# A change to a kernel

A Trainium2 kernel in Tile. Each change is traced through the code before it is run; then its result is given, and at the end why.

## The inputs

From the reference program:

~~~python
D_MODEL = 1024
BATCH = 1
SEQ = 1024
DEPTH = 1
CHUNK = 64
Q_BLOCK = 128
MLA_WIDTH = D_MODEL // 2
MLA_V_DIM = 64
MLA_HEADS = MLA_WIDTH // MLA_V_DIM
MLA_QK_NOPE = 64
MLA_QK_ROPE = 32
MLA_Q_RANK = D_MODEL // 4
MLA_KV_RANK = D_MODEL // 8
ROPE_THETA = 10000.0
GDN_WIDTH = D_MODEL // 4
GDN_HEAD_DIM = 64
GDN_HEADS = GDN_WIDTH // GDN_HEAD_DIM
GDN_CONV = 4
POOL_WIDTH = D_MODEL - MLA_WIDTH - GDN_WIDTH
POOL_WINDOWS = (2, 4, 8, 16)
POOL_GROUPS = 4
POOL_GROUP_DIM = POOL_WIDTH // POOL_GROUPS
MIX_WIDTH = MLA_WIDTH + GDN_WIDTH + POOL_WIDTH
IN_SIZES = (MLA_Q_RANK, MLA_KV_RANK, MLA_QK_ROPE, GDN_WIDTH, GDN_WIDTH, GDN_WIDTH, GDN_WIDTH, GDN_HEADS, GDN_HEADS, POOL_WIDTH)
IN_PROJ_DIM = sum(IN_SIZES)
N_GROUPS = 4
EXPERTS_PER_GROUP = 8
N_EXPERTS = N_GROUPS * EXPERTS_PER_GROUP
TOP_K = 2
EXPERT_FF = D_MODEL // 4
MOE_BLOCK = 128
DEEPNORM_ALPHA = (2 * DEPTH) ** 0.25
DEEPNORM_BETA = (8 * DEPTH) ** -0.25
LN_EPS = 1e-5
RMS_EPS = 1e-6
F32 = jnp.float32
def setup_inputs(seed=0):
    out = dict(first_inputs(seed))
    for name, value in second_inputs(seed + 1).items():
        if name != "x":
            out[name + "_2"] = value
    return out
def setup_inputs(seed=0):
    import zlib
    import numpy as np
    out = dict(_drawn_inputs(seed))
    spreads = {}
    factors = {'mla_q_norm': 8.0,
     'mla_kv_norm': 6.065,
     'gdn_out_norm': 3.46,
     'pool_scale': 3.654,
     'router_b_group': 8.0,
     'router_b_expert': 8.0,
     'ffn1_norm_2': 2.93,
     'mix_norm_2': 4.642,
     'na_rpb_2': 8.0,
     'ssm_lam_re_2': 64.0,
     'ssm_lam_im_2': 18.203,
     'ssm_log_dt_2': 18.929,
     'ssm_b_re_2': 35.968,
     'ssm_b_im_2': 37.375,
     'ssm_c_re_2': 35.597,
     'ssm_c_im_2': 35.936,
     'ssm_glu_b_2': 64.0,
     'ffn2_norm_2': 3.345,
     'ple_norm_2': 51.744}
    for name, (base, spread) in spreads.items():
        noise = np.random.default_rng([zlib.crc32(name.encode()), seed]).standard_normal(out[name].shape)
        drawn = base * np.exp(spread * noise) if base else spread * noise
        out[name] = __import__('jax').numpy.asarray(drawn.astype(out[name].dtype))
    for name, factor in factors.items():
        out[name] = (out[name] * factor).astype(out[name].dtype)
    return out
~~~

## The kernel

This version passes the check below. Parts that the changes do not touch are left out, as marked.

~~~python
import itertools
import math
from contextlib import ExitStack
import numpy as np
import concourse.bass as bass
import concourse.tile as tile
from concourse import mybir
from concourse._compat import with_exitstack
import concourse._compat as _compat
def _quiet(msg, *args, **kwargs):
    pass
_compat.warn_once_per_call_stack = _quiet
_compat.log.warn_once_per_call_stack = _quiet
F32 = mybir.dt.float32
F32R = mybir.dt.float32r
BF16 = mybir.dt.bfloat16
I32 = mybir.dt.int32
AF = mybir.ActivationFunctionType
ALU = mybir.AluOpType
AX = mybir.AxisListType
PSUM = bass.MemoryType.PSUM
DRAM = bass.MemoryType.DRAM
D = 1024
T = 1024
NH = 512
HEADS = 8
NEG = -1.0e30
ALPHA = 2.0 ** 0.25
CAP = 104
LN_EPS = 1e-5
RMS_EPS = 1e-6
# ... lines 32 to 34 left out
    same = (p[:, None] // 64) == (p[None, :] // 64)
# ... lines 36 to 86 left out
VEC = {}
def _vec(name, width):
    VEC[name] = (sum(w for _, w in VEC.values()), width)
# ... lines 90 to 93 left out
NVEC = sum(w for _, w in VEC.values())
# ... lines 95 to 99 left out
    def put(name, a):
        s, w = VEC[name]
        v[:, s:s + w] = a
# ... lines 103 to 197 left out
def kernel_body(ctx: ExitStack, tc: tile.TileContext, I, C, out, taps=None, stop=99):
    nc = tc.nc
    taps = taps or {}
    sb = ctx.enter_context(tc.tile_pool(name="sb", bufs=1))
    pp = ctx.enter_context(tc.tile_pool(name="pp", bufs=1, space=PSUM))
    dr = ctx.enter_context(tc.tile_pool(name="dr", bufs=1, space=DRAM))
    def unit(tag, bufs):
        return lambda name="u", dt=F32: sb.tile([128, NH], dt, name=name, tag=tag, bufs=bufs)
    tA, tB, tC, tD, tE, tW = (unit(n, k) for n, k in (("A", 26), ("B", 16), ("C", 8), ("D", 10), ("E", 8), ("W", 12)))
    def raw(name="raw", cols=1024):
        return sb.tile([128, cols], F32, name=name, tag="raw", bufs=3)
    def tmp(name="tmp"):
        return sb.tile([128, NH], F32, name=name, tag="tmp", bufs=4)
    def tmpG(name="tmpG"):
        return sb.tile([128, NH], F32, name=name, tag="tmpG", bufs=2)
    def sub(name, cols=1024):
        return sb.tile([128, cols], F32, name=name, tag="sub", bufs=2)
    def bank(tag, bufs):
        return lambda name="b": pp.tile([128, NH], F32, name=name, tag=tag, bufs=bufs)
    bkA, bkP, bkB = bank("bA", 3), bank("bP", 3), bank("bB", 2)
    def small(cols, name, dt=F32, bufs=2):
        return sb.tile([128, cols], dt, name=name, tag=f"s_{name}", bufs=bufs)
    def const(cols, name, dt=F32):
        return sb.tile([128, cols], dt, name=name)
    def late(cols, name):
        return sb.tile([128, cols], F32, name=name, tag="late", bufs=2)
    def tap(name, dst, src):
        if name in taps:
            nc.sync.dma_start(dst(taps[name]), src)
# ... lines 227 to 229 left out
    ident, strict, lowerT, before, run64, tot0, tot1, ropesel = (s[:, i * 128:(i + 1) * 128] for s in (sq, sq1) for i in range(4))
    ones = const(128, "ones")
    nc.vector.memset(ones, 1.0)
    def vec(name, j, w=1):
        s = VEC[name][0]
        return vecs[:, s + j:s + j + w]
    half = lambda h: slice(h * NH, (h + 1) * NH)
    def hilo(hi, lo, src):
        nc.scalar.copy(hi, src)
        return nc.vector.tensor_sub(lo, src, hi.bitcast(F32)).ins
    def parts(hi, lo):
        return lambda a, n: (hi[:, a:a + n], lo[:, a:a + n])
    def mm3(ps, wh, wl, xh, xl, s, e, pin=False):
        i = nc.tensor.matmul(ps, wh, xh, start=s, stop=False)
        if pin:
            tc.keep_in_program_order(i)
        nc.tensor.matmul(ps, wh, xl, start=False, stop=False)
        nc.tensor.matmul(ps, wl, xh, start=False, stop=e)
    class W2:
        def __init__(self, src, cols, alloc=None, eng=None, stage=None, pin=False, scale=None, later=False):
            r = (stage or raw)("raw")
            i = (eng or nc.sync).dma_start(r[:, :cols], src)
            if pin:
                tc.keep_in_program_order(i)
            self.parts, self.todo = [], (r, cols, alloc, scale)
            if not later:
                self.split()
        def split(self):
            r, cols, alloc, scale = self.todo
            for s in range(0, cols, NH):
                n = min(NH, cols - s)
                hi, lo = (alloc or tW)("wh", F32R), (alloc or tW)("wl", F32R)
                if scale:
                    nc.gpsimd.tensor_mul(r[:, s:s + n], r[:, s:s + n], scale[s // NH])
                hilo(hi[:, :n], lo[:, :n], r[:, s:s + n])
                self.parts.append((hi, lo))
        def __call__(self, a, n):
            hi, lo = self.parts[a // NH]
            a %= NH
            return hi[:, a:a + n], lo[:, a:a + n]
    def rstd_rows(ps_ms, n, dim, eps):
        x = small(n, f"rx{n}", bufs=2)
        nc.vector.tensor_scalar(x, ps_ms, 1.0 / dim, eps, op0=ALU.mult, op1=ALU.add)
        return inverse_root(x, n)
    def inverse_root(x, n, s=None, r=None):
        s = small(n, f"rs{n}", bufs=2) if s is None else s
        nc.scalar.activation(s, x, AF.Sqrt)
        r = small(n, f"rr{n}", bufs=2) if r is None else r
        nc.vector.reciprocal(r, s)
        nc.vector.tensor_mul(s, r, r)
        nc.vector.tensor_mul(s, s, x)
        nc.vector.tensor_scalar(s, s, -0.5, 1.5, op0=ALU.mult, op1=ALU.add)
        nc.vector.tensor_mul(r, r, s)
        return r
    def sum_squares(srcs, bank, eng=nc.vector):
        acc = tmp("acc")
        for i, s in enumerate(srcs):
            if i == 0:
                nc.scalar.activation(acc, s, AF.Square)
            else:
                t = tmp("sqt")
                nc.scalar.activation(t, s, AF.Square)
                eng.tensor_add(acc, acc, t)
        for j in range(4):
            nc.tensor.matmul(bank[:, j:j + 1], acc[:, j * 128:(j + 1) * 128], ones[:, 0:1], start=True, stop=True)
    def bcast_rows(cols, bank):
        for j in range(4):
            nc.tensor.matmul(bank[:, j * 128:(j + 1) * 128], cols[:, j:j + 1].to_broadcast([128, 128]), ident,
                             start=True, stop=True)
# ... lines 299 to 325 left out
    def load(k):
        xk, wr_ = (tB("xk"), tB("xk")), tB("wk")
        for h in range(2):
            queue(xk[h], I["xT"][k * 128:(k + 1) * 128, half(h)])
        queue(wr_[:, 0:384], I["w_in_k"][k])
        return xk, wr_
# ... lines 332 to 340 left out
        wh, wl = tW("wkh", F32R), tW("wkl", F32R)
# ... lines 342 to 355 left out
    def proj_fm(j, h, w):
        b = bkA()
        for k in range(8):
            mm3(b, *w(k * 128, 128), *hT[k, h], k == 0, k == 7)
        return b
    def w_in_tile(j):
        return W2(I["w_in_fm"][j].rearrange("p k f -> p (k f)"), 1024)
    for i, s in enumerate((sq, sq1)):
        nc.scalar.dma_start(s, C["sq"][:, 4 * i:4 * i + 4].rearrange("p a b -> p (a b)"))
    modrows = dr.tile([4, 1024], F32, name="modrows")
# ... lines 366 to 383 left out
        def finish():
            b = bkB()
            nc.tensor.matmul(b[0:1, :], ones[:, 0:1], acc, start=True, stop=True)
            nc.vector.scalar_tensor_tensor(bm[0:1, :], b[0:1, :], 0.0 if i == 1 else 1.0, bm[0:1, :], op0=ALU.add, op1=ALU.add)
            nc.sync.dma_start(modrows[i:i + 1, half(h)], bm[0:1, :])
        return finish
    def mod_run():
        for i in range(4):
            for h in range(2):
                f = mod_rows(i, h)
                yield
                f()
        yield
# ... lines 397 to 453 left out
    def gate_sums():
        b = bkB()
        for i, m in enumerate((run64, tot0, tot1)):
            nc.tensor.matmul(b[:, i * 32:(i + 1) * 32], m, gg, start=True, stop=True)
        nc.vector.tensor_copy(gc, b[:, 0:32])
        nc.scalar.activation(egc, gc, AF.Exp)
        for r, i in ((slice(0, 64), 1), (slice(64, 128), 2)):
            nc.vector.tensor_sub(kds[r], b[r, i * 32:(i + 1) * 32], gc[r])
        nc.scalar.activation(kds, kds, AF.Exp)
        nc.scalar.activation(egl0, b[:, 32:64], AF.Exp)
        nc.scalar.activation(egl1, b[:, 64:96], AF.Exp)
        nc.vector.tensor_mul(bge, beta, egc)
# ... lines 466 to 489 left out
    d_blk = dr.tile([3, 128, 1024], F32, name="d_blk")
    d_qk = dr.tile([8, 128, NH], F32, name="d_qk")
    d_kq = dr.tile([8, 128, NH], F32, name="d_kq")
    Am, kb = {}, {}
    def chunk_matrices(t):
        al = tB if t < 4 else tA
# ... lines 496 to 511 left out
        E, X = al("E"), al("X")
# ... lines 513 to 555 left out
    def step():
        for f in itertools.islice(side, 1):
            f()
    yT = dr.tile([D, T], F32, name="yT")
    def store_yT(row, h, ps, scale=None, alloc=tmp):
        y = alloc("yo")
        if scale is None:
            nc.scalar.copy(y, ps)
        else:
            nc.scalar.mul(y, ps, scale)
        nc.sync.dma_start(yT[row * 128:(row + 1) * 128, half(h)], y)
        tap("yT", lambda a: a[row * 128:(row + 1) * 128, half(h)], y)
# ... lines 568 to 602 left out
    def pool_mix(j):
        for h in range(2):
            b = bkA()
            nc.tensor.matmul(b, mixes[j][0], mixes[j][1][:, half(h)], start=True, stop=True)
            store_yT(6 + j, h, b, vec("pool_scale", j))
# ... lines 608 to 667 left out
        t_ = tmp("cn")
# ... lines 669 to 680 left out
        hi, lo = ckn[t // 4]
        s = slice((t % 4) * 128, (t % 4 + 1) * 128)
        wh, wl = wv(0, 512)
# ... lines 684 to 693 left out
        t_ = tmpG("fs")
# ... lines 695 to 733 left out
    S, S_ = {}, late(512, "S")
# ... lines 735 to 777 left out
    def state_norm():
        for i in range(4):
            s_ = tmpG("sq")
            nc.scalar.activation(s_, oo[i], AF.Square)
            nc.vector.tensor_reduce(so[:, i * 8:(i + 1) * 8], h8(s_), axis=AX.X, op=ALU.add)
        ro = rstd_rows(so, 32, 64.0, RMS_EPS)
        for i in range(4):
            nc.vector.tensor_mul(h8(oo[i]), h8(oo[i]), ro[:, i * 8:(i + 1) * 8, None].to_broadcast([128, 8, 64]))
            (nc.gpsimd, nc.vector)[i % 2].tensor_mul(oo[i], oo[i], zs[i])
    def state_out():
        for h in range(2):
            for j in range(2):
                b = bkB()
                for t in range(4):
                    nc.tensor.transpose(b[:, t * 128:(t + 1) * 128],
                                        oo[2 * h + t // 2][:, (t % 2) * 256 + j * 128:(t % 2) * 256 + (j + 1) * 128], ident)
                hi, lo = tA("yh", F32R), tA("yl", F32R)
                hilo(hi, lo, b)
                yt[4 + j, h] = parts(hi, lo)
                if "yT" in taps:
                    store_yT(4 + j, h, b, alloc=tmpG)
    def brow(src, i, alloc, eng=None):
        a = [alloc("row") for _ in range(2)]
        for h in range(2):
            (eng or nc.scalar).dma_start(a[h], src[i:i + 1, half(h)].to_broadcast([128, NH]))
        return a
    xr1 = [dr.tile([T, NH], F32, name=f"xr1{n}") for n in range(2)]
    gt1, w_half = [], {}
    def wo_load(n):
        if n == 0:
            gt1.extend(brow(modrows, 0, tA))
            for k in (6, 7):
                for h in range(2):
                    yt[k, h] = W2(yT[k * 128:(k + 1) * 128, half(h)], NH, tA, stage=sub)
        w_half[n] = [W2(I["w_out"][k * 128:(k + 1) * 128, half(n)], NH, tB, stage=sub, scale=gt1[n:]) for k in range(4, 8)]
    def wo_first(n, t):
        x_ = tmpG("x_")
        nc.sync.dma_start(x_, I["x"][t * 128:(t + 1) * 128, half(n)])
        b = bkB()
        for k in range(4):
            mm3(b, *yt[4 + k, t // 4]((t % 4) * 128, 128), *w_half[n][k](0, NH), k == 0, k == 3)
        nc.vector.scalar_tensor_tensor(x_, x_, ALPHA, b, op0=ALU.mult, op1=ALU.add)
        nc.sync.dma_start(xr1[n][t * 128:(t + 1) * 128, :], x_)
# ... lines 821 to 825 left out
    SPLIT = {1: [1], 2: [2], 3: [3], 4: [4], 5: [3, 2], 6: [3, 3], 7: [4, 3], 8: [4, 4]}
    ym, hq, P_, PT, cur = {}, {}, {}, {}, {}
    def head_in(hd):
        w = W2(I["w_qk"][hd], 320)
        qT, kT = {}, {}
        for h in range(2):
            b = bkA()
            for j in range(2):
                mm3(b, *w(j * 128, 128), *cqn[j, h], j == 0, j == 1)
            t_ = tmp("q")
            nc.vector.tensor_mul(t_, b, RT[h])
            qT[h] = (tD("qh", F32R), tD("ql", F32R))
            hilo(*qT[h], t_)
            b = bkA()
            mm3(b[0:64, :], *w(256, 64), *ckn[h], True, True)
            kT[h] = kr[hd % 2, h]
            hilo(kT[h][0][0:64, :], kT[h][1][0:64, :], b[0:64, :])
        hq[hd] = qT, kT, small(8, "rsum")
    def scores(hd, qb):
# ... lines 845 to 848 left out
        for n in SPLIT[qb + 1]:
            b = bkA("sc")
            c = 0
            while c < n:
                kk = k0 + c
                m = min(n - c, 4 - kk % 4)
                kh, kl = (a[:, (kk % 4) * 128:(kk % 4 + m) * 128] for a in kT[kk // 4])
                mm3(b[:, c * 128:(c + m) * 128], qh, ql, kh, kl, True, kk + m < qb + 1)
                c += m
            k0 += n
            banks.append((b, n))
        b, n = banks[-1]
        nc.tensor.matmul(b[:, n * 128 - 64:n * 128], mrow[0:1, 0:128], mrow[0:1, 128:192], start=False, stop=True)
# ... lines 862 to 869 left out
        P = []
        for i, (b, n) in enumerate(banks):
            p_ = tE("P")
            nc.scalar.activation(p_[:, 0:n * 128], b[:, 0:n * 128], AF.Exp, bias=nb, scale=scale, accum_out=sm[:, i:i + 1])
            P.append((p_, n))
        if len(banks) == 2:
            nc.vector.tensor_add(sm[:, 0:1], sm[:, 0:1], sm[:, 1:2])
        nc.vector.reciprocal(rsum[:, qb:qb + 1], sm[:, 0:1])
        P_[hd, qb] = P
    def turn(hd, qb):
        o = []
        for i, (p_, n) in enumerate(P_.pop((hd, qb))):
            b = bkP("pt")
            for c in range(n):
                nc.tensor.transpose(b[:, c * 128:(c + 1) * 128], p_[:, c * 128:(c + 1) * 128], ident)
            pt = tmp("PT")
            if (qb + i) % 2:
                nc.scalar.copy(pt[:, 0:n * 128], b[:, 0:n * 128])
            else:
                nc.vector.tensor_copy(pt[:, 0:n * 128], b[:, 0:n * 128])
            o += [pt[:, c * 128:(c + 1) * 128] for c in range(n)]
        PT[hd, qb] = o
    def weigh(hd, qb):
        for kk, pt in enumerate(PT.pop((hd, qb))):
            nc.tensor.matmul(cur["bo"][:, qb * 64:(qb + 1) * 64], pt, vt[kk][:, hd * 64:(hd + 1) * 64], start=kk == 0, stop=kk == qb)
    def head_out(hd):
        bo, rsum = cur["bo"], hq.pop(hd)[2]
        if hd % 2 == 0:
            cur["ym"] = [tE("ym") for h in range(2)]
# ... lines 899 to 903 left out
        if hd % 2 == 1:
            for h in range(2):
# ... lines 906 to 908 left out
                if hd > 3:
                    al = tB if hd < 7 else tD
                    hi, lo = al("yh", F32R), al("yl", F32R)
                    hilo(hi, lo, b)
                    yt[hd // 2, h] = parts(hi, lo)
                if hd < 4 or "yT" in taps:
                    store_yT(hd // 2, h, b)
    between = {39: state_norm, 47: state_out, 41: lambda: wo_load(0), 51: lambda: wo_load(1)}
    firsts = [(n, t) for n in range(2) for t in range(8)]
    order = [(hd, qb) for hd in range(8) for qb in (7, 0, 6, 1, 5, 2, 4, 3)]
    LEAD, TURN = 2, 1
# ... lines 920 to 942 left out
    if stop <= 2:
        return
    wo = [W2(I["w_out"][k * 128:(k + 1) * 128, :], 1024, (tW, tW, tW, tC)[k], scale=gt1) for k in range(4)]
    for i in range(10, 16):
        wo_first(*firsts[i])
    lg, lb, sc2, sh2 = brow(I["rows"], 4, tE), brow(I["rows"], 5, tE), brow(modrows, 2, tE), brow(modrows, 1, tE)
    for n in range(2):
# ... lines 950 to 954 left out
        nc.scalar.mul(lb[n], lb[n], ALPHA)
    wr = late(288, "wr")
    nc.scalar.dma_start(wr, I["w_router"].rearrange("p k c -> p (k c)"))
    br = const(36, "br")
    nc.scalar.dma_start(br, I["b_router"][0:1, :].to_broadcast([128, 36]))
# ... lines 960 to 962 left out
    h2d = [dr.tile([T, NH], F32, name=f"h2d{n}") for n in range(2)]
    r1d = [dr.tile([T, NH], F32, name=f"r1d{n}") for n in range(2)]
    bl = bkB("bl")
    def wo_last(t):
        xr = raw("xr")
        for n in range(2):
            nc.sync.dma_start(xr[:, half(n)], xr1[n][t * 128:(t + 1) * 128, :])
        st, mv, nm = small(12, "st"), small(2, "mv"), small(1, "nm")
        for n in range(2):
            b = bkA()
            for k in range(4):
                mm3(b, *yt[k, t // 4]((t % 4) * 128, 128), *wo[k](n * NH, NH), k == 0, k == 3)
            nc.vector.tensor_add(xr[:, half(n)], xr[:, half(n)], b)
            nc.vector.bn_stats(st[:, n * 6:(n + 1) * 6], xr[:, half(n)])
        nc.vector.bn_aggr(mv, st.rearrange("p (h c) -> p h c", h=2))
        rs = rstd_rows(mv[:, 1:2], 1, 1.0, LN_EPS)
        nc.vector.scalar_tensor_tensor(nm, mv[:, 0:1], -1.0, rs, op0=ALU.mult, op1=ALU.mult)
        h2 = [tD("h2") for _ in range(2)]
        for n in range(2):
            x = tD("x1")
            nc.scalar.activation(x, xr[:, half(n)], AF.Identity, bias=nm, scale=rs)
            nc.vector.tensor_mul(h2[n], x, sc2[n])
            nc.vector.tensor_add(h2[n], h2[n], sh2[n])
            nc.sync.dma_start(h2d[n][t * 128:(t + 1) * 128, :], h2[n])
            nc.gpsimd.tensor_mul(x, x, lg[n])
            nc.gpsimd.tensor_add(x, x, lb[n])
            nc.sync.dma_start(r1d[n][t * 128:(t + 1) * 128, :], x)
            tap("x1", lambda a: a[t * 128:(t + 1) * 128, half(n)], x)
        return h2
    def router(t, h2):
        for h in range(2):
            b = bkP()
            for k in range(4):
                nc.tensor.transpose(b[:, k * 128:(k + 1) * 128], h2[h][:, k * 128:(k + 1) * 128], ident)
            hT_ = tmp("h2T")
            nc.scalar.copy(hT_, b)
            for k in range(4):
                kk = 4 * h + k
                nc.tensor.matmul(bl[:, t * 36:(t + 1) * 36], hT_[:, k * 128:(k + 1) * 128], wr[:, kk * 36:(kk + 1) * 36],
                                 start=kk == 0, stop=kk == 7)
    def load_weights(e, part, down=None, lo=tA, wide=None):
        ws = []
        for name in part:
            src = I["moe_w_" + name][bass.ds(e * 128, 128), :]
            if name != "down":
                w = [tA("wr") for _ in range(4)]
            else:
                w = wide() if wide else [t_[:, half(i)] for t_ in (raw("wr"), sub("wr")) for i in range(2)]
            for i in range(4):
                tc.keep_in_program_order(nc.sync.dma_start(w[i], src[:, half(i)]))
            ws.append((w, (tB, tB) if name == "gate" else (tB, lo) if name == "up" else (down or tW,) * 2))
        return ws
    def split_weights(ws, eng=None):
        o = []
        for w, (ah, al) in ws:
            hi, lo = [], []
            for i in range(4):
                hi.append(ah("wh", F32R))
                lo.append(al("wl", F32R))
                nc.scalar.copy(hi[i], w[i])
                (eng or (nc.gpsimd if i == 3 else nc.vector)).tensor_sub(lo[i], w[i], hi[i].bitcast(F32))
            o.append(lambda a, n, hi=hi, lo=lo: (hi[a // NH][:, a % NH:a % NH + n], lo[a // NH][:, a % NH:a % NH + n]))
        return o
    loaded, gathered = {}, {}
    LO0 = tD
    def expert_loads(e, part=("gate", "up", "down")):
        if e < 32:
            loaded[e] = loaded.get(e, []) + load_weights(e, part, None, LO0 if e == 0 else tA, wide3 if e == 3 else None)
    def wide3():
        r = raw("wr")
        return [r[:, half(i)] for i in range(2)] + [tmpG("wr") for _ in range(2)]
    last = None
    for t in range(8):
        h2 = wo_last(t)
        if last:
            router(*last)
        last = t, h2
        if t in (1, 3):
            expert_loads(t // 2, ("gate", "up"))
    early = {0: split_weights(loaded[0], nc.gpsimd)}
    router(*last)
    for e in range(2):
        expert_loads(e, ("down",))
    expert_loads(2)
    expert_loads(3)
    if stop <= 3:
        return
    pages, room = [], [0]
    def ctile(name, cols, dt=F32):
        if dt != F32:
            return const(cols, name, dt)
        if room[0] < cols:
            pages.append(tE("page"))
            room[0] = NH
        room[0] -= cols
        return pages[-1][:, NH - room[0] - cols:NH - room[0]]
    v3 = lambda a, n: a.rearrange("p (t c) -> p t c", t=8)
    V = nc.vector
    L = ctile("L", 288)
    V.tensor_add(v3(L, 36), v3(bl[:, 0:288], 36), br[:, None, :].to_broadcast([128, 8, 36]))
    L3 = v3(L, 36)
    def first_max(z, n, name):
        m, d, o, q = ctile(name + "m", 8), ctile(name + "d", 8 * n), ctile(name + "o", 8 * n), ctile(name + "q", 8)
        V.tensor_reduce(m, z, axis=AX.X, op=ALU.max)
        V.tensor_sub(v3(d, n), z, m[:, :, None].to_broadcast([128, 8, n]))
        V.tensor_scalar(o, d, 0.0, None, op0=ALU.is_equal)
        V.tensor_mul(v3(o, n), v3(o, n), desc8[:, None, 8 - n:8].to_broadcast([128, 8, n]))
        V.tensor_reduce(q, v3(o, n), axis=AX.X, op=ALU.max)
        V.tensor_tensor(v3(o, n), v3(o, n), q[:, :, None].to_broadcast([128, 8, n]), op=ALU.is_equal)
        return m, d, o
    _, gd, og = first_max(L3[:, :, 0:4], 4, "g")
# ... lines 1074 to 1081 left out
    m1_, _, o1 = first_max(v3(sel, 8), 8, "e")
    V.scalar_tensor_tensor(sel, o1, NEG, sel, op0=ALU.mult, op1=ALU.add)
    m2_, _, o2 = first_max(v3(sel, 8), 8, "f")
# ... lines 1085 to 1092 left out
    O = [tE(f"O{a}") for a in range(2)]
# ... lines 1094 to 1114 left out
    for a in range(2):
        pm, p_ = tE("pm"), ctile(f"pos{a}", 8)
        V.tensor_mul(pm[:, 0:256], O[a][:, 0:256], bp[:, 0:256])
        V.tensor_reduce(p_, v3(pm[:, 0:256], 32), axis=AX.X, op=ALU.add)
        pos.append(p_)
    bt = bkB("bt")
    for t in range(8):
        for a in range(2):
            R, W = tmp("R")[:, 0:CAP], Rw[a][:, t * 64:(t + 1) * 64]
            V.tensor_scalar(R, iota[:, 0:CAP], pos[a][:, t:t + 1], None, op0=ALU.is_equal)
            nc.tensor.matmul(bt[0:CAP, 0:64], R, W, start=t + a == 0, stop=t + a == 8)
    def slot_rows(ps, n, src, dst):
        f = small(n, f"sr{n}")
        r = slice(0, CAP)
        i = V.tensor_scalar(src[r], ps, -1.0, 0.0, op0=ALU.add, op1=ALU.max)
        V.tensor_scalar(f[r], ps, 0.5, beyond[r], op0=ALU.is_lt, op1=ALU.mult)
        V.scalar_tensor_tensor(dst[r], ps, -1.0, f[r], op0=ALU.add, op1=ALU.add)
        return i.ins
    table, dest, wslot = ctile("table", 32, I32), ctile("dest", 32, I32), const(32, "wslot")
    tabled = slot_rows(bt[0:CAP, 0:32], 32, table, dest)
    V.tensor_copy(wslot[0:CAP], bt[0:CAP, 32:64])
    with tc.issue_after(tabled):
        xb, xend, zero = ctile("xb", 32), ctile("xend", 32), ctile("zero", 32)
        V.memset(zero, 1.0)
        V.tensor_scalar(xb, cnt, float(CAP), None, op0=ALU.is_gt)
# ... lines 1140 to 1146 left out
        for a in range(2):
# ... lines 1148 to 1157 left out
            V.scalar_tensor_tensor(sf, e_, float(CAP), p_, op0=ALU.mult, op1=ALU.add)
            slotf.append(sf)
    XMAX = (2 * T - 2) // CAP
    def gather(rows):
        xg = [tD("xg") for _ in range(2)]
        for n in range(2):
            nc.gpsimd.indirect_dma_start(out=xg[n][0:CAP, :], out_offset=None, in_=h2d[n],
                                         in_offset=bass.IndirectOffsetOnAxis(ap=rows[0:CAP, :], axis=0))
        return xg
    def expert_up(xg, ws):
        xT = []
        for h in range(2):
            b = bkB()
            for k in range(4):
                nc.tensor.transpose(b[:, k * CAP:(k + 1) * CAP], xg[h][0:CAP, k * 128:(k + 1) * 128], ident[0:CAP, 0:CAP])
            hi, lo = (tC(n_, F32R)[:, 0:4 * CAP] for n_ in ("xTh", "xTl"))
            hilo(hi, lo, b[:, 0:4 * CAP])
            xT.append((hi, lo))
        b = bkA()
        for i, w in enumerate(ws[:2]):
            for k in range(8):
                c = slice((k % 4) * CAP, (k % 4 + 1) * CAP)
                mm3(b[0:CAP, i * 256:(i + 1) * 256], xT[k // 4][0][:, c], xT[k // 4][1][:, c], *w(k * 256, 256), k == 0, k == 7)
        a_ = tmp("a")[0:CAP]
        nc.scalar.activation(a_[:, 0:256], b[0:CAP, 0:256], AF.Silu)
        V.tensor_mul(a_[:, 0:256], a_[:, 0:256], b[0:CAP, 256:512])
        return a_
    def expert_down(a_, wd, dst, ws):
        b = bkB()
        for f in range(2):
            nc.tensor.transpose(b[:, f * CAP:(f + 1) * CAP], a_[:, f * 128:(f + 1) * 128], ident[0:CAP, 0:CAP])
        ah, al = (tD(n_, F32R)[:, 0:2 * CAP] for n_ in ("ah", "al"))
        hilo(ah, al, b[:, 0:2 * CAP])
        for n in range(2):
            b = bkP()[0:CAP]
            for f in range(2):
                c = slice(f * CAP, (f + 1) * CAP)
                mm3(b, ah[:, c], al[:, c], *wd(f * 1024 + n * NH, NH), f == 0, f == 1)
            y = tmp("y")[0:CAP]
            V.scalar_tensor_tensor(y, b, ws[0:CAP], gt2[n][0:CAP], op0=ALU.mult, op1=ALU.mult)
            nc.gpsimd.indirect_dma_start(out=r1d[n], out_offset=bass.IndirectOffsetOnAxis(ap=dst[0:CAP, :], axis=0), in_=y,
                                         in_offset=None, bounds_check=T - 1, oob_is_err=False, compute_op=ALU.add)
    gathered[0] = gather(table[:, 0:1])
    gt2 = brow(modrows, 3, tE, nc.gpsimd)
    with tc.issue_after(routed.ins), tc.issue_after(tabled):
        early[0].extend(split_weights(loaded[0][2:], nc.gpsimd))
        early[1] = split_weights(loaded[1], nc.vector)
    for e in range(33):
        if 0 < e < 32:
            gathered[e] = gather(table[:, e:e + 1])
        if e == 0:
            continue
        e -= 1
        if e > 1:
            expert_loads(e + 2)
        ws = early.pop(e) if e in early else split_weights(loaded.pop(e))
        up = expert_up(gathered.pop(e), ws), ws[2], dest[:, e:e + 1], wslot[:, e:e + 1]
        if e:
            expert_down(*last)
        last = up
    expert_down(*last)
    def ffn_weights(i, f, alloc=None):
        return [W2(I[f"ffn{i}{c}"][f].rearrange("p k f -> p (k f)"), 1024, al) for c, al in (("_g", None), ("_u", alloc))]
    ws0 = ffn_weights(1, 0)
    ple_d = dr.tile([D, T], F32, name="ple_d")
    pr_ = {}
    for k in range(2):
        for h in range(2):
            pr_[k, h] = tW("pT")
            nc.sync.dma_start(pr_[k, h], I["pT"][k * 128:(k + 1) * 128, half(h)])
    for q in range(4):
        pr_[q] = tC("pw")
        nc.sync.dma_start(pr_[q].rearrange("p (d c) -> p d c", d=2), I["ple_w_proj"][2 * q:2 * q + 2].rearrange("d p k f -> p d (k f)"))
    def ple_products():
        ps = {}
        o = itertools.chain((tA for _ in range(6)), (tD for _ in range(10)))
        for n, r in pr_.items():
            hi, lo = ps[n] = tB("ph", F32R), tB("pl", F32R)
            nc.scalar.copy(hi, r)
            nc.gpsimd.tensor_sub(lo, r, hi.bitcast(F32))
        for q in range(4):
            for h in range(2):
                yield
                for d in range(2):
                    b = (bkA, bkP)[d]()
                    for k in range(2):
                        c = slice(d * 256 + k * 128, d * 256 + (k + 1) * 128)
                        mm3(b, *(x_[:, c] for x_ in ps[q]), *ps[k, h], k == 0, k == 1)
                    y = next(o)("py")
                    nc.scalar.copy(y, b)
                    nc.scalar.dma_start(ple_d[(2 * q + d) * 128:(2 * q + d + 1) * 128, half(h)], y)
    kx, kx128 = const(1, "kx"), const(1, "kx128")
    V.memset(kx, 0.0)
    V.memset(kx128, 32.0 * CAP)
    xrow = const(1, "xrow")
    with tc.For_i(0, nc.values_load(nextra[0:1, 0:1], min_val=0, max_val=XMAX)) as ik:
        t_ = tmpG("xe")
        V.tensor_scalar(t_[:, 0:32], xend, kx, None, op0=ALU.is_le)
        V.tensor_reduce(xrow, t_[:, 0:32], axis=AX.X, op=ALU.add)
        wrow = small(1, "wrow", I32)
        V.tensor_copy(wrow, xrow)
        bt = bkB("bt")
        for t in range(8):
            for a in range(2):
                R = tmp("R")
                V.tensor_scalar(R[:, 0:CAP], iota[:, 0:CAP], kx128, slotf[a][:, t:t + 1], op0=ALU.add, op1=ALU.is_equal)
                V.tensor_copy(R[:, 128:129], place[:, t:t + 1])
                V.tensor_copy(R[:, 129:130], pw[:, a * 8 + t:a * 8 + t + 1])
                nc.tensor.matmul(bt[0:CAP, 0:2], R[:, 0:CAP], R[:, 128:130], start=t + a == 0, stop=t + a == 8)
        xrows, xdest, xws = small(1, "xrows", I32), small(1, "xdest", I32), small(1, "xws")
        slot_rows(bt[0:CAP, 0:1], 1, xrows, xdest)
        V.tensor_copy(xws[0:CAP], bt[0:CAP, 1:2])
        V.tensor_scalar_add(kx, kx, 1.0)
        V.tensor_scalar_add(kx128, kx128, float(CAP))
        xe = nc.values_load(wrow[0:1, 0:1], engines=[mybir.EngineType.SP], min_val=0, max_val=31)
        ws = split_weights(load_weights(xe, ("gate", "up", "down"), tA))
        expert_down(expert_up(gather(xrows), ws), ws[2], xdest, xws)
    def rms(srcs):
        b = bkB("ssq")
        sum_squares(srcs, b, nc.gpsimd)
        return rms_rows(b)
    def rms_rows(b):
        r4 = rstd_rows(b[:, 0:4], 4, D, RMS_EPS)
        b = bkB("rst")
        bcast_rows(r4, b)
        rb = late(NH, "rb")
        nc.scalar.copy(rb, b)
        return rb, r4
    gain2, bias2 = const(8, "gain2"), const(8, "bias2")
    V.tensor_mul(gain2, vec("ln2_g", 0, 8), vec("ffn1", 0, 8))
    V.tensor_mul(bias2, vec("ln2_b", 0, 8), vec("ffn1", 0, 8))
    rT, xr2, t2, sq_sum, normed = {}, {}, {}, {}, {}
    x_d = dr.tile([D, T], F32, name="x_d")
    G_ORDER = (0, 4, 1, 5, 2, 6, 3, 7)
    def second_loads():
        for t in range(8):
            for n in range(2):
                xr2[t, n] = tA("xr2")
                tc.keep_in_program_order(nc.sync.dma_start(xr2[t, n], r1d[n][t * 128:(t + 1) * 128, :]))
    class Seven:
        def __init__(self):
            self.x = {}
            self.rest = itertools.chain((tA for _ in range(26)), (None for _ in range(4)), (tD for _ in range(10)))
            self.half_ = None
        def tiles(self, name):
            if name in ("B11", "T1"):
                return tB("xh", F32R), tB("xl", F32R)
            o = []
            for _ in range(2):
                al = next(self.rest)
                if al:
                    o.append(al("x7", F32R))
                elif self.half_ is None:
                    p = sb.tile([128, 1024], F32R, name="x7", tag="sub", bufs=2)
                    o.append(p[:, half(0)])
                    self.half_ = p[:, half(1)]
                else:
                    o.append(self.half_)
                    self.half_ = None
            return o
        def put(self, name, g, t_, hi_from=None):
            hi, lo = self.x[name, g] = self.tiles(name)
            if hi_from:
                hi_from(hi)
            else:
                nc.scalar.copy(hi, t_)
            return (nc.gpsimd if name in ("T4",) else V).tensor_sub(lo, t_, hi.bitcast(F32)).ins
        def sums(self, g, val, sub_):
            a = tmpG("T1")
            sub_(a, 0, 1, val(0, 0))
            self.put("T1", g, a)
            self.put("B22", g, val(1, 1))
            b = tmpG("T2")
            sub_(b, 1, 1, a)
            self.put("T2", g, b)
            a = tmpG("T4")
            sub_(a, 1, 0, b)
            self.put("T4", g, a)
            a = tmpG("T3")
            sub_(a, 1, 1, val(0, 1))
            self.put("T3", g, a)
# ... lines 1339 to 1378 left out
    def later_rms(acc):
        b = bkB("ssq")
        for j in range(4):
            nc.tensor.matmul(b[:, j:j + 1], acc[:, j * 128:(j + 1) * 128], ones[:, 0:1], start=True, stop=True)
        return rms_rows(b)
    def norm_split(r, g, h):
        o = []
        for k in range(8):
            al = tA if h * 16 + 2 * k < 26 else tE
            hi, lo = al("hnh", F32R), al("hnl", F32R)
            nc.scalar.mul(hi, r[k, h], vec(g, k))
            V.scalar_tensor_tensor(lo, r[k, h], vec(g, k), hi.bitcast(F32), op0=ALU.mult, op1=ALU.subtract)
            o.append((hi, lo))
        return (o,) + rms([r[k, h] for k in range(8)])
    def norm_seven(r, g, h, X):
        for k in G_ORDER:
            if h == 0:
                hi, lo = X.x["B11" if k < 4 else "B21", k % 4] = X.tiles("B11" if k < 4 else "B21")
                nc.scalar.mul(hi, r[k, h], vec(g, k))
                V.scalar_tensor_tensor(lo, r[k, h], vec(g, k), hi.bitcast(F32), op0=ALU.mult, op1=ALU.subtract)
            elif k >= 4:
                def val(j, l):
                    t_ = tmp("hn")
                    V.tensor_scalar_mul(t_, r[k - 4 + 4 * j, l], vec(g, k - 4 + 4 * j))
                    return t_
# ... lines 1404 to 1406 left out
    def feed_forward(i, X, entry, after, ws0=None):
        name = f"ffn{i}"
        act_d = dr.tile([22, 2, 128, NH], F32, name=name + "_act")
        src = lambda f, c: I[name + "_" + c][f].rearrange("p k f -> p (k f)")
        rb = {}
        def gated(f, h, g, u):
            nc.scalar.activation(g, g, AF.Silu)
            nc.gpsimd.tensor_mul(g, g, u)
            nc.sync.dma_start(act_d[f, h], g)
        s1 = {}
        def first_half(f, ws):
            s1[f] = raw("s1")
            gu = []
            for j, bk in enumerate((bkA, bkP)):
                for m in range(2):
                    yield
                    b = bk("b1")
                    for k in range(4):
                        mm3(b, *ws[m](j * NH + k * 128, 128), *X.x[("B11", "B21")[j], k], k == 0, k == 3, f == 1 and j == 1)
                    if j == 0:
                        nc.scalar.copy(s1[f][:, half(m)], b)
                    else:
                        gu.append(tE("gu"))
                        V.tensor_add(gu[m], s1[f][:, half(m)], b)
            yield
# ... lines 1432 to 1434 left out
        def second_half():
            bs = {(f, m): (bkA, bkP)[f]("b2") for f in range(2) for m in range(2)}
            for k in range(4):
                yield
                for j in range(2):
                    for (f, m), b in bs.items():
                        mm3(b, *ws[f][m](j * NH + k * 128, 128), *X.x[("T1", "B22")[j], k], j + k == 0, j + k == 4)
            pair_loads(1, 0)
            yield
# ... lines 1444 to 1451 left out
        NAMES = ("A11", "S2", "A12", "S3", "S1", "A22", "S4")
        MOVING = ("B11", "T2", "B21", "T3", "T1", "T4", "B22")
        blocks, ops = {}, {}
        def pair_loads(p, m):
            o = blocks[p, m] = {}
            for i_ in range(2):
                s = src(2 * p + i_, "gu"[m])
                if m:
                    r = raw("wu")
                    nc.sync.dma_start(r, s)
                for j in range(2):
                    if m == 0:
                        t_ = tE("wg")
                        nc.sync.dma_start(t_, s[:, half(j)])
                    o[f"A{i_ + 1}{j + 1}"] = r[:, half(j)] if m else t_
        def pair_sums(p):
            for n, a, b_, op in (("S1", "A21", "A22", 1), ("S2", "S1", "A11", 0), ("S3", "A11", "A21", 0), ("S4", "A12", "S2", 0)):
                for m in range(2):
                    o = blocks[p, m]
                    o[n] = tC(n)
                    (nc.gpsimd.tensor_add if op else nc.gpsimd.tensor_sub)(o[n], o[a], o[b_])
        def operand(n):
            p, q, m = n
            hi, lo = ops[n] = tW("wh", F32R), tW("wl", F32R)
            hilo(hi, lo, blocks[p, m][NAMES[q]])
        prods = [(p, q, m) for p in range(1, 11) for q in range(7) for m in range(2)]
        AHEAD = 5
        s_, u2, u3, c_ = {}, {}, {}, {}
        def product(n):
            p, q, m = n
            b = (bkA, bkP)[m]()
            hi, lo = ops.pop(n)
            for k in range(4):
                c = slice(k * 128, (k + 1) * 128)
                mm3(b, hi[:, c], lo[:, c], *X.x[MOVING[q], k], k == 0, k == 3)
            if q == 0:
                s_[m] = tmpG("s1")
                nc.scalar.copy(s_[m], b)
            elif q == 1:
                u2[m] = tmp("u2")
                V.tensor_add(u2[m], s_[m], b)
            elif q == 3:
                u3[m] = tmp("u3")
                V.tensor_add(u3[m], u2[m], b)
# ... lines 1496 to 1504 left out
        def w2(f, c, al):
            return W2(src(f, c), 1024, al)
        ws = [ws0 or [w2(0, c, tW) for c in "gu"]]
        def start_pair():
            ws.append([W2(src(1, c), 1024, al, later=True) for c, al in (("g", tW), ("u", tE))])
            yield from first_half(0, ws[0])
            for w in ws[1]:
                w.split()
            yield from first_half(1, ws[1])
# ... lines 1514 to 1545 left out
        QA, QB = ("A11", "A12", "S2", "S3", "A22", "S1", "S4"), ("B11", "B21", "T2", "T3", "T4", "T1", "B22")
        spare = itertools.cycle((tmp, tmp, tmp, tmp, tmpG, tmpG))
        def down_sums(ps, q):
            for n, a, op, b_, to in {0: (("T3", "B22", 0, "B12", "B12"), ("S3", "A11", 0, "A21", "A21"),
                                         ("T2", "T3", 1, "B11", None), ("S2", "A22", 0, "S3", None)),
                                     1: (("T4", "B21", 0, "T2", "B21"), ("T1", "B22", 0, "T2", "B11"),
                                         ("S1", "S2", 1, "A11", "A11"), ("S4", "A12", 0, "S2", "A12"))}.get(q, ()):
                for p in ps:
                    o = blocks[p]
                    t_ = o[to] if to else next(spare)(n)
                    (nc.gpsimd.tensor_add if op else nc.gpsimd.tensor_sub)(t_, o[a], o[b_])
                    o[n] = t_
        def down_operands(ps, q):
            for p in ps:
                hi, lo = tW("wh", F32R), tW("wl", F32R)
                hilo(hi, lo, blocks[p][QA[q]])
                xh, xl = tB("ah", F32R), tB("al", F32R)
                hilo(xh, xl, blocks[p][QB[q]])
                ops[p, q] = hi, lo, xh, xl
            down_sums(ps, q)
        acc, r = {}, {}
        def down_products(ps, q, first):
            o = [ops.pop((p, q)) for p in ps]
            for d in range(4):
                b = (bkA, bkP)[d % 2]()
                c = slice(d * 128, (d + 1) * 128)
                for n, (hi, lo, xh, xl) in enumerate(o):
                    mm3(b, hi[:, c], lo[:, c], xh, xl, n == 0, n == len(o) - 1)
                if first:
                    acc[q, d] = (tA if len(acc) < 26 else tE)("acc")
                    nc.scalar.copy(acc[q, d], b)
                else:
                    V.tensor_add(acc[q, d], acc[q, d], b)
        def residual(h, ds):
            for d in ds:
                r[d, h] = (tD if h else tC)("r")
                nc.scalar.dma_start(r[d, h], x_d[d * 128:(d + 1) * 128, half(h)])
        def join(eng, to, a):
            for d in range(4):
                eng.tensor_add(acc[to, d], acc[to, d], acc[a, d])
        def settle(q, i_, h):
            for d in range(4):
                V.scalar_tensor_tensor(r[d + 4 * i_, h], acc[q, d], 0.5, r[d + 4 * i_, h], op0=ALU.mult, op1=ALU.add)
# ... lines 1589 to 1644 left out
    def run(steps, n=99):
        for _ in itertools.islice(steps, n):
            pass
# ... lines 1648 to 1678 left out
        def __init__(self, alloc):
            self.alloc, self.room = alloc, 0
        def __call__(self, cols):
            if self.room < cols:
                self.page, self.room = self.alloc("page"), NH
            self.room -= cols
            return self.page[:, NH - self.room - cols:NH - self.room]
    TWO_PI = 2.0 * math.pi
    MAGIC = 12582912.0
# ... lines 1688 to 1705 left out
    def reduce_angle(pg, b):
        n, r = pg(32), pg(32)
        V.tensor_scalar(n, b, 1.0 / TWO_PI, None, op0=ALU.mult)
        V.tensor_scalar(n, n, MAGIC, None, op0=ALU.add)
        V.tensor_scalar(n, n, MAGIC, None, op0=ALU.subtract)
        hi = 6.28125
        mid = f32(np.float32(np.round((TWO_PI - hi) * 2 ** 20) / 2 ** 20))
        lo = TWO_PI - hi - mid
        V.scalar_tensor_tensor(r, n, -hi, b, op0=ALU.mult, op1=ALU.add)
        V.scalar_tensor_tensor(r, n, -mid, r, op0=ALU.mult, op1=ALU.add)
        V.scalar_tensor_tensor(r, n, -lo, r, op0=ALU.mult, op1=ALU.add)
        return r
    PI_ = 3.1415925
    halfpi = const(1, "halfpi")
    V.memset(halfpi, math.pi / 2)
    def sincos(pg, b):
        r, s_, c_ = reduce_angle(pg, b), pg(32), pg(32)
        V.tensor_scalar(r, r, -PI_, PI_, op0=ALU.max, op1=ALU.min)
        nc.scalar.activation(s_, r, AF.Sin)
        nc.scalar.activation(c_, r, AF.Abs)
        nc.scalar.activation(c_, c_, AF.Sin, scale=-1.0, bias=halfpi)
        return r, s_, c_
    d_mi = dr.tile([8, 2, 128, NH], F32, name="d_mi")
    d_cr = dr.tile([8, 2, 128, NH], F32, name="d_cr")
    d_ph = dr.tile([8, 2, 128, NH], F32, name="d_ph")
    d_kd = dr.tile([32, 16, 15, 16], F32, name="d_kd")
    r8s = const(32, "r8s")
    def ssm_prepare():
# ... lines 1734 to 1791 left out
        CD = [sub("cd") for _ in range(2)]
# ... lines 1793 to 1799 left out
    def ssm_block(st, dirn, blk, kt):
        PR, PIm, Bb, Ct, _, CD = st
# ... lines 1802 to 1807 left out
        def cmul(re, im, a, b, pr, pi, neg):
            x_ = tmpG("x_")
            nc.gpsimd.tensor_mul(v4(re), mt(a), pr)
            nc.gpsimd.tensor_mul(v4(x_), mt(b), pi)
            nc.gpsimd.tensor_sub(re, re, x_)
            x_ = tmpG("x_")
            V.tensor_mul(v4(im), mt(a), pi)
            V.tensor_mul(v4(x_), mt(b), pr)
            if neg:
                V.scalar_tensor_tensor(im, im, -1.0, x_, op0=ALU.mult, op1=ALU.subtract)
            else:
                V.tensor_add(im, im, x_)
        M = [tB("M") for _ in range(2)]
# ... lines 1821 to 1827 left out
        R = [tB("CR") for _ in range(2)]
# ... lines 1829 to 1881 left out
    r_d = dr.tile([D, T], F32, name="r_d")
# ... lines 1883 to 1885 left out
    qk_d = dr.tile([1024, T], F32, name="qk_d")
    s_d = dr.tile([NH, 8, 128], F32, name="s_d")
    g_d = dr.tile([2048, T], F32, name="g_d")
    def proj2(src, j, h, w):
        b = bkA()
        for k in range(8):
            mm3(b, *w(k * 128, 128), *un[h][0][k], k == 0, k == 7)
        return b
# ... lines 1894 to 1917 left out
    def gate_out(j, h, y):
        nc.scalar.activation(y, y, AF.Sigmoid)
        nc.sync.dma_start(g_d[j * 128:(j + 1) * 128, half(h)], y)
    def block_sums(g, late):
# ... lines 1922 to 1927 left out
        def times(j, l):
            o = tmpG("hn")
            nc.scalar.mul(o, x[j, l], vec("mix", g + 4 * j))
            return o
        def less(j, l, a, n_=None):
            o = tE("T")
            V.scalar_tensor_tensor(o, x[j, l], vec("mix", g + 4 * j), a, op0=ALU.mult, op1=ALU.subtract)
            if n_:
                X7[n_, g] = al = [{"T1": tA, "T4": tD}.get(n_, tB)("x7", F32R) for _ in range(2)]
                hilo(*al, o)
            return o
# ... lines 1939 to 1972 left out
        hi, lo = ops7[p, q] = tW("wh", F32R), tW("wl", F32R)
# ... lines 1974 to 1980 left out
        hi, lo = ops7.pop((p, q))
# ... lines 1982 to 1987 left out
        elif q in (1, 3):
# ... lines 1989 to 2006 left out
    for q in range(4):
# ... lines 2008 to 2019 left out
        X = {}
# ... lines 2021 to 2064 left out
        by = (bkB("ye"), bkB("yo"))
# ... lines 2066 to 2186 left out
    NA_LEAD = 3
# ... lines 2188 to 2230 left out
        ws = W2(I["w_ssm_out"][d].rearrange("p k f -> p (k f)"), NH)
# ... lines 2232 to 2247 left out
    def mix_out(d, h, w, rr):
        b = bkP()
        for k in range(8):
            mm3(b, *w(k * 128, 128), *ms[k, h], k == 0, k == 7)
        r2[d, h] = (tD if h else tC)("r2")
        V.tensor_add(r2[d, h], rr, b)
        nc.sync.dma_start(x_d[d * 128:(d + 1) * 128, half(h)], r2[d, h])
        tap("h4T", lambda a: a[d * 128:(d + 1) * 128, half(h)], r2[d, h])
# ... lines 2256 to 2265 left out
    def second_entry(rb, pair, pair2):
        rb.update(enumerate(rb2))
        run(pair)
        run(pair2)
# ... lines 2270 to 2297 left out
    def turned(t, n, al):
        b = al()
        for k in range(4):
            nc.tensor.transpose(b[:, k * 128:(k + 1) * 128], r2[4 * n + k, t // 4][:, (t % 4) * 128:(t % 4 + 1) * 128], ident)
        return b
    for ts in ((0, 1, 2, 3), (4, 5), (6, 7)):
        h, n_ = ts[0] // 4, len(ts) * 128
# ... lines 2305 to 2327 left out
def kernel(**inputs):
# ... lines 2329 to 2333 left out
    ap = {k: nc.dram_tensor(k, a.shape, mybir.dt.from_np(a.dtype), kind="ExternalInput").ap()
          for k, a in arrays.items()}
    out = nc.dram_tensor("out_0_dram", (1, T, D), F32, kind="ExternalOutput").ap()
# ... lines 2337 to 2342 left out
~~~

## The check

Each version is built for the chip and then run in the instruction-level simulator with its race detector on. The run must end, and the outputs must be finite and agree with the reference within bounds. A version can fail by a data race, a semaphore race, a deadlock, NaN or inf, wrong values, a read of memory that it has not written, or a refusal by the build. The simulator fills memory that was never written with NaN and refuses most reads of bytes that still belong to an earlier tile. Tile gives a tile its slot at its first write; tiles of one tag take their slots in the order in which the code first writes them, while other ready work may be reordered; a deadlock over slots is found when the kernel is built.

## Change 1, to the kernel above

~~~diff
--- before.py
+++ after.py
@@ -1000,37 +1000,40 @@
                 kk = 4 * h + k
                 nc.tensor.matmul(bl[:, t * 36:(t + 1) * 36], hT_[:, k * 128:(k + 1) * 128], wr[:, kk * 36:(kk + 1) * 36],
                                  start=kk == 0, stop=kk == 7)
-    def load_weights(e, part, down=None, lo=tA, wide=None):
+    def wide(n):
+        o = []
+        for al in ((raw, raw), (raw, sub), (sub, None))[n]:
+            t_ = al("wr") if al else None
+            o += [t_[:, half(i)] if al else tmpG("wr") for i in range(2)]
+        return o
+    def load_weights(e, part, n=1, up=None):
         ws = []
         for name in part:
             src = I["moe_w_" + name][bass.ds(e * 128, 128), :]
-            if name != "down":
-                w = [tA("wr") for _ in range(4)]
-            else:
-                w = wide() if wide else [t_[:, half(i)] for t_ in (raw("wr"), sub("wr")) for i in range(2)]
+            w = wide(n) if name == "down" else [tA("wr") for _ in range(4)]
             for i in range(4):
                 tc.keep_in_program_order(nc.sync.dma_start(w[i], src[:, half(i)]))
-            ws.append((w, (tB, tB) if name == "gate" else (tB, lo) if name == "up" else (down or tW,) * 2))
+            ws.append((w, {"gate": (tB, tB), "up": up or UP}.get(name)))
         return ws
     def split_weights(ws, eng=None):
         o = []
-        for w, (ah, al) in ws:
+        for w, al in ws:
+            if al is None:
+                o.append(lambda a, n, w=w: w[a // NH][:, a % NH:a % NH + n])
+                continue
             hi, lo = [], []
             for i in range(4):
-                hi.append(ah("wh", F32R))
-                lo.append(al("wl", F32R))
+                hi.append(al[0]("wh", F32R))
+                lo.append(al[1]("wl", F32R))
                 nc.scalar.copy(hi[i], w[i])
                 (eng or (nc.gpsimd if i == 3 else nc.vector)).tensor_sub(lo[i], w[i], hi[i].bitcast(F32))
             o.append(lambda a, n, hi=hi, lo=lo: (hi[a // NH][:, a % NH:a % NH + n], lo[a // NH][:, a % NH:a % NH + n]))
         return o
     loaded, gathered = {}, {}
-    LO0 = tD
+    UP = tW, tW
     def expert_loads(e, part=("gate", "up", "down")):
         if e < 32:
-            loaded[e] = loaded.get(e, []) + load_weights(e, part, None, LO0 if e == 0 else tA, wide3 if e == 3 else None)
-    def wide3():
-        r = raw("wr")
-        return [r[:, half(i)] for i in range(2)] + [tmpG("wr") for _ in range(2)]
+            loaded[e] = loaded.get(e, []) + load_weights(e, part, e % 3)
     last = None
     for t in range(8):
         h2 = wo_last(t)
@@ -1044,7 +1047,8 @@
     for e in range(2):
         expert_loads(e, ("down",))
     expert_loads(2)
-    expert_loads(3)
+    expert_loads(3, ("gate", "up"))
+    early[0] += split_weights(loaded[0][2:])
     if stop <= 3:
         return
     pages, room = [], [0]
@@ -1186,13 +1190,13 @@
         b = bkB()
         for f in range(2):
             nc.tensor.transpose(b[:, f * CAP:(f + 1) * CAP], a_[:, f * 128:(f + 1) * 128], ident[0:CAP, 0:CAP])
-        ah, al = (tD(n_, F32R)[:, 0:2 * CAP] for n_ in ("ah", "al"))
-        hilo(ah, al, b[:, 0:2 * CAP])
+        aT = tD("aT")[:, 0:2 * CAP]
+        nc.scalar.copy(aT, b[:, 0:2 * CAP])
         for n in range(2):
             b = bkP()[0:CAP]
             for f in range(2):
                 c = slice(f * CAP, (f + 1) * CAP)
-                mm3(b, ah[:, c], al[:, c], *wd(f * 1024 + n * NH, NH), f == 0, f == 1)
+                nc.tensor.matmul(b, aT[:, c], wd(f * 1024 + n * NH, NH), start=f == 0, stop=f == 1)
             y = tmp("y")[0:CAP]
             V.scalar_tensor_tensor(y, b, ws[0:CAP], gt2[n][0:CAP], op0=ALU.mult, op1=ALU.mult)
             nc.gpsimd.indirect_dma_start(out=r1d[n], out_offset=bass.IndirectOffsetOnAxis(ap=dst[0:CAP, :], axis=0), in_=y,
@@ -1200,21 +1204,26 @@
     gathered[0] = gather(table[:, 0:1])
     gt2 = brow(modrows, 3, tE, nc.gpsimd)
     with tc.issue_after(routed.ins), tc.issue_after(tabled):
-        early[0].extend(split_weights(loaded[0][2:], nc.gpsimd))
-        early[1] = split_weights(loaded[1], nc.vector)
+        early[1] = split_weights(loaded[1][:1])
     for e in range(33):
         if 0 < e < 32:
             gathered[e] = gather(table[:, e:e + 1])
         if e == 0:
             continue
         e -= 1
-        if e > 1:
-            expert_loads(e + 2)
-        ws = early.pop(e) if e in early else split_weights(loaded.pop(e))
-        up = expert_up(gathered.pop(e), ws), ws[2], dest[:, e:e + 1], wslot[:, e:e + 1]
+        if e in (0,):
+            pass
+        elif e < 31:
+            early[e + 1] = split_weights(loaded[e + 1][:1])
+        ws = early.pop(e)
+        up = expert_up(gathered.pop(e), ws), split_weights(loaded.pop(e)[2:])[0], dest[:, e:e + 1], wslot[:, e:e + 1]
         if e:
             expert_down(*last)
+            expert_loads(e + 2, ("down",))
         last = up
+        if e < 31:
+            early[e + 1] += split_weights(loaded[e + 1][1:2])
+        expert_loads(e + 4, ("gate", "up"))
     expert_down(*last)
     def ffn_weights(i, f, alloc=None):
         return [W2(I[f"ffn{i}{c}"][f].rearrange("p k f -> p (k f)"), 1024, al) for c, al in (("_g", None), ("_u", alloc))]
@@ -1270,7 +1279,7 @@
         V.tensor_scalar_add(kx, kx, 1.0)
         V.tensor_scalar_add(kx128, kx128, float(CAP))
         xe = nc.values_load(wrow[0:1, 0:1], engines=[mybir.EngineType.SP], min_val=0, max_val=31)
-        ws = split_weights(load_weights(xe, ("gate", "up", "down"), tA))
+        ws = split_weights(load_weights(xe, ("gate", "up", "down"), up=(tA, tA)))
         expert_down(expert_up(gather(xrows), ws), ws[2], xdest, xws)
     def rms(srcs):
         b = bkB("ssq")
~~~

### Trace

1. The diff, hunk by hunk.
 - `wide(n)` is new. It builds four 512-column pieces: n=0 is two `raw`, n=1 is `raw` + `sub`, n=2 is `sub` + two `tmpG`.
 - `load_weights` takes `n` and `up`. Down weights carry `None` as allocators; up goes to `UP = tW, tW`.
 - `split_weights` returns the unsplit fp32 pieces for `None`. `LO0` and `wide3` are removed, and `expert_loads` passes `e % 3`.
 - Prologue: expert 3 loads only gate and up, and `early[0]` gains its down entry.
 - `expert_down`: one fp32 `aT` from tag D, and one matmul per f into a `bP` bank in place of `mm3`.
 - Main loop: gate is split one expert ahead before `expert_up`, up is split after it, down is loaded two ahead, and gate/up four ahead.
 - Extra loop: `up=(tA, tA)`, with n defaulting to 1.

2. Names and shapes. `wide(2)` evaluates `al("wr") if al else None`. For the `None` entry the inner list takes the `tmpG("wr")` branch, so `t_[...]` is never evaluated on None. Each call gives four pieces of [128, 512]. `src[:, half(i)]` for i = 0..3 covers columns 0..2047. The lambda's `w[a // NH]` is called with a = `f * 1024 + n * NH`, that is 0, 512, 1024, 1536, so indices 0..3 in full width. This closes.

3. The new matmul. `aT = tD("aT")[:, 0:2 * CAP]` is F32 [128, 208], and `nc.scalar.copy(aT, b[:, 0:2 * CAP])` writes all of it from two transposes of 104 columns each. Stationary is [128, 104] fp32, moving is [128, 512] fp32, output is [104, 512] fp32 in one 2 KiB bank. Both operands are plain F32, and both come from SBUF starting at partition 0. An fp32 matmul of this width already stands in `finish`: `ones[:, 0:1]` against `acc`. The Trainium skill gives a moving maximum of 128×512 for all dtypes and an output of at most one bank, and both hold. Flags are start at f=0 and stop at f=1, with the group alone in its bank; nothing else writes that `bkP` tile. Full fp32 products replace the three split products, so accuracy is not lost. This closes.

4. Does every expert have its list entries when read?
 - Prologue: `loaded[0]` and `loaded[1]` are [gate, up, down] (t=1, t=3, then the down loop). `loaded[2]` is complete. `loaded[3]` is [gate, up].
 - `early[0]` is [gate, up, down]. `early[1]` is [gate] from `loaded[1][:1]`.
 - e=0: `ws = early.pop(0)`; `loaded.pop(0)[2:]` is [down]; `early[1] += ` up; load 4 gate/up.
 - e=1: `early[2]` = gate; pop `early[1]` = [gate, up]; `expert_down` of 0; `expert_loads(3, ("down",))` makes `loaded[3]` complete; `early[2] +=` up; load 5.
 - e=2: down for 4. e=3: `loaded.pop(3)[2:]` is one entry, as appended at e=1. A general e finds down appended at e-2 and gate/up at e-4.
 - e=30: `early[31]` from `loaded[31]`, whose gate/up came at e=27 and down at e=29. e=31: neither branch runs, pop `early[31]`, `expert_down` of 30; loads 33 and 35 are stopped by `if e < 32`. The final `expert_down` handles 31.
 No key or index error arises.

5. Slots for the down pieces. `raw` has 3, `sub` 2, `tmpG` 2. Expert 0 takes raw 1 and 2, expert 1 raw 3 and sub 1, expert 2 sub 2 and both tmpG: the three tags are exactly full. Expert 3 needs two raw, loaded at e=1 after `expert_down(*last)` for expert 0 is traced, whose matmuls are the last readers. Expert 4 at e=2 needs raw and sub, both released by expert 1's down just before. Expert 5 at e=3 needs sub and two tmpG, released by expert 2's down. The cycle repeats with period 3. At 29 (n=2) the tmpG pair is taken last; its down runs at e=30, before `tmpG("xe")` in the extra loop. Experts 30 and 31 release raw and sub before or with the last `expert_down`, so `ffn_weights` follows. No wait points forward.

6. Might routing code need `tmpG` while expert 2 holds it until its down matmul? The omitted routing lines cannot be read directly. In the passing version `expert_loads(3)` took both tmpG slots at the same code position, and they were freed only by expert 3's split into W slots that earlier experts' down products must free, which in turn need the routing. A tmpG written first in the routing would have waited on itself there. The printed routing lines use `ctile`, `tE` and `tmp`. This closes on those lines.

7. Tag A, 26. Experts 0, 1 and 2 hold 24; expert 3 needs 8, so 6 must be freed by expert 0. `early[0] = split_weights(loaded[0], nc.gpsimd)` is traced earlier and is the only reader of those 8. At e=0 expert 4 needs 6 from expert 1: its gate split is traced ahead of the loop, its up split on the line before. Middle trip e=10: experts 11, 12 and 13 hold 24; loading 14 needs expert 11's, whose gate was split at the top of the trip and up just above. The sync DMAs kept in program order therefore wait only on earlier splits and earlier downs.

8. Tag B, 16. Gate 0 takes 8, gate 1 takes 8. Gate 2 at e=1 waits for gate 0, last read by `expert_up` of 0, already traced. For e=10, gate 11 waits for gate 9, read at e=9. Earlier B owners (`w_half`, the `yh` pair) end with `wo_first` and `wo_last`, before the early splits.

9. Tag W, 12. `wo` for k = 0..2 holds 3 × 4 = 12 until `wo_last(7)`. `early[0]` takes 8 for up after that call. Up 1 needs 8 with 4 free; the other 4 come from up 0, read by `expert_up` of 0, traced before `early[e + 1] +=`. The PE work of `expert_up(0)` needs no up 1, so no circle. After the loop, `ws0` 8 plus `pT` 4 fill W, waiting on `expert_up` of 31. That closes too.

10. Extra loop. With W held by `ws0` and `pT`, up must avoid W, and `up=(tA, tA)` does. A needs 4 + 4 raw weights and 8 split pieces, 16 of 26. B takes 8 for gate. Down takes one raw and one sub; `ws0` staged through raw and its readers are the two `hilo` loops traced earlier. `split_weights` returns three entries, so `ws[2]` is the unsplit down. `tC` keeps 4 `pw` plus 4 `xT` tiles out of 8. This fits.

11. Tag D, 10. Per expert: two `xg` and one `aT`, fewer than before; `LO0` also left D. `gather` of e+1 comes before `expert_down` of e-1, and each old tile's reader precedes the next write by several trips.

12. Ordering of removed and moved splits. Down bytes are written by sync DMAs and read by TensorE through tracked tiles, so waits are generated. Reuse of a raw slot waits on the matmul that read it. The `issue_after` block in the diff now covers only gate 1's split, adding, for its Scalar and Vector instructions, edges to earlier routing instructions only. The up splits' GpSimd share (`i == 3`) falls between indirect DMAs, whose inputs are all traced earlier. No new race appears.

13. Weighing. No step found a fault. Tags keep their tile sizes and buffer counts, so space does not grow. The riskiest new access is TensorE reading down weights straight from `raw`, `sub` and `tmpG`, which hold their slots for longer. It is closed by `expert_loads(e + 2, ("down",))` standing after `expert_down(*last)`, which frees exactly the pieces of the same residue class. The remaining doubt is scheduling in omitted lines. The forecast is a pass.

Verdict before the run: it passes the check (chance of passing: 86 in 100).

### Result

The version passed the check.

## Why change 1 passed

A near version deadlocked:

~~~text
DeadlockException: Deadlock detected!
Tile wh_12455 (needed by I-12299, BassTileLoopBlock from kernel.py::1257) is waiting for a slot of tag 'W' of pool 'sb' (bufs=12); all of that tag's slots are held by pT_12264, pT_12266, pT_12268, pT_12270, wh_12245, wh_12249, wh_12255, wh_12259, wl_12246, wl_12250, wl_12256, wl_12260.
If the tiles on a line above must be live at the same time, raise bufs= for their tag or give some of them another tag.
  line 2341, in kernel: with tile.TileContext(nc, schedule_with_timeline_sim=True) as tc:
~~~

From that version to this one (the hunks that bear on the fault; 3 others are left out):

~~~diff
--- before.py
+++ after.py
@@ -1007,5 +1007,5 @@
             o += [t_[:, half(i)] if al else tmpG("wr") for i in range(2)]
         return o
-    def load_weights(e, part, n=1):
+    def load_weights(e, part, n=1, up=None):
         ws = []
         for name in part:
@@ -1014,5 +1014,5 @@
             for i in range(4):
                 tc.keep_in_program_order(nc.sync.dma_start(w[i], src[:, half(i)]))
-            ws.append((w, {"gate": (tB, tB), "up": UP}.get(name)))
+            ws.append((w, {"gate": (tB, tB), "up": up or UP}.get(name)))
         return ws
     def split_weights(ws, eng=None):
@@ -1275,5 +1280,5 @@
         V.tensor_scalar_add(kx128, kx128, float(CAP))
         xe = nc.values_load(wrow[0:1, 0:1], engines=[mybir.EngineType.SP], min_val=0, max_val=31)
-        ws = split_weights(load_weights(xe, ("gate", "up", "down")))
+        ws = split_weights(load_weights(xe, ("gate", "up", "down"), up=(tA, tA)))
         expert_down(expert_up(gather(xrows), ws), ws[2], xdest, xws)
     def rms(srcs):
~~~

The place that could most easily have deadlocked is tag W at the extra loop. `ws0 = ffn_weights(1, 0)` makes two 1024-column `W2` objects. Each takes two `wh` and two `wl` from W, which is 8, and the four `pT` tiles fill the other 4 of `bufs=12`. Of the printed users of those tiles, `feed_forward` is defined below the `tc.For_i` loop, and `ple_products` is defined above it but is a generator that nothing runs before the loop. The loop is scheduled as one block.

With `UP = tW, tW`, the loop's up split would ask for 8 more W tiles. In the near version `load_weights(xe, ("gate", "up", "down"))` did so. Its message lists exactly 4 `pT`, 4 `wh` and 4 `wl` as holders and `wh_12455`, needed by the `BassTileLoopBlock`, as the waiter. Likely that waiter is the first up piece of the loop.

In this version `up=(tA, tA)` is passed and `up or UP` honours it. The loop then takes 8 raw and 8 split tiles from A, 16 of 26, 8 gate tiles from B, and none from W. The kernel before the change was protected by `load_weights(xe, ..., tA)`, with `lo=tA` for up: its pieces went to B and A.

The deciding rule, that a tile waits until a slot of its tag is released, comes from the message and the code.

On a chip. No chip run of this version is shown, and a pass in the simulator leaves that open.

The trace in hindsight. The forecast was right. Step 10 decided it: W is full with `ws0` and `pT`, so up "must avoid W, and `up=(tA, tA)` does". Its counts hold on recount: 8 + 8 = 16 of 26 in A, 8 in B, 4 `pw` + 4 `xT` = 8 in C. Step 9's 8 + 4 = 12 matches the holders the message lists.

Step 13 ranked the unsplit down weights as the riskiest access, while the near run broke at the W tag.

Step 6 rested partly on left-out routing lines and argued from the earlier version's tmpG holders; the pass settles that open doubt, and the scheduling doubt in step 13, for the build and simulator.

To carry over. When a weight split moves to another pool tag through a shared default, recount that tag at every caller, including a runtime loop placed after tiles that fill the tag and are read only after the loop.
